# A change to a kernel

A Trainium2 kernel in Tile for eight cores. Each change is traced through the code before it is run; then its result is given, and at the end why.

## The inputs

From the reference program:

~~~python
D_MODEL = 1024
BATCH = 1
SEQ = 256
DEPTH = 1
GRID_W = 64
CTX_LEN = 256
D_MIX = D_MODEL
N_MIXERS = 4
W_GROUP = D_MIX // N_MIXERS
N_SUB = 4
D_SUB = W_GROUP // N_SUB
OFF_A_X = 0
OFF_A_G = W_GROUP
OFF_B = 2 * W_GROUP
OFF_C = 3 * W_GROUP
OFF_D = 4 * W_GROUP
D_IN = 6 * W_GROUP
RG_CONV = 4
RG_C = 8.0
POOL_WINDOWS = (2, 4, 8, 16)
CONF_KERNEL = 31
N_EXPERTS = 32
TOP_K = 4
D_FF = D_MODEL
SWIGLU_LIMIT = 7.0
SWIGLU_ALPHA = 1.702
MOE_BLOCK = 256
EPS = 1e-6
kernel_name = "hybrid_rglru_pool_fourier_conformer_moe_dit"
_first_inputs = setup_float32
_narrow_inputs = setup_float32
~~~

The reference program's inputs, by name, type and shape, before any split over the cores:

~~~text
x: bfloat16 [1, 256, 1024]
c: bfloat16 [1, 1024]
ctx: bfloat16 [1, 256, 1024]
c_ctx: bfloat16 [1024]
w_mod: bfloat16 [1, 1024, 6144]
b_mod: bfloat16 [1, 6144]
norm1_g: bfloat16 [1, 1024]
norm2_g: bfloat16 [1, 1024]
w_in: bfloat16 [1, 1024, 1536]
b_in: bfloat16 [1, 1536]
conv_a_w: bfloat16 [1, 2, 4, 256]
conv_a_b: bfloat16 [1, 2, 256]
w_rg_r: bfloat16 [1, 2, 4, 64, 64]
b_rg_r: bfloat16 [1, 2, 4, 64]
w_rg_i: bfloat16 [1, 2, 4, 64, 64]
b_rg_i: bfloat16 [1, 2, 4, 64]
rg_lambda: bfloat16 [1, 2, 256]
w_pool: bfloat16 [1, 4, 64, 64]
b_pool: bfloat16 [1, 4, 64]
pool_scale: bfloat16 [1, 256]
w_four: bfloat16 [1, 4, 64, 64]
b_four: bfloat16 [1, 4, 64]
conv_d_w: bfloat16 [1, 31, 256]
conv_d_b: bfloat16 [1, 256]
ln_d_g: bfloat16 [1, 256]
ln_d_b: bfloat16 [1, 256]
w_pw: bfloat16 [1, 256, 256]
b_pw: bfloat16 [1, 256]
w_out: bfloat16 [1, 1024, 1024]
b_out: bfloat16 [1, 1024]
w_router: bfloat16 [1, 1024, 32]
b_router: bfloat16 [1, 32]
w_gu: bfloat16 [1, 32, 1024, 2048]
b_gu: bfloat16 [1, 32, 2048]
w_down: bfloat16 [1, 32, 1024, 1024]
b_down: bfloat16 [1, 32, 1024]
final_norm_g: bfloat16 [1024]
~~~

## The kernel

This version passes the check below. Parts that the changes do not touch are left out, as marked.

~~~python
import numpy as np
import ml_dtypes
import concourse.bass as bass
import concourse.tile as tile
from concourse import mybir
BF = mybir.dt.bfloat16
F32 = mybir.dt.float32
AF = mybir.ActivationFunctionType
ALU = mybir.AluOpType
AX = mybir.AxisListType
EPS = 1e-6
ALL8 = [list(range(8))]
C8 = ("core_a", "core_b", "hbm")
C4 = ("core_a", "core_b")
CAP = 128
def input_shard_spec():
    return {
        "w_mod": (None, None, C8),
        "b_mod": (None, C8),
        "conv_a_w": (None, None, None, C4),
        "conv_a_b": (None, None, C4),
        "w_rg_r": (None, None, C4, None, None),
# ... lines 23 to 41 left out
    }
def _pos():
    q = 256
    omega = 1.0 / (10000.0 ** (np.arange(q, dtype=np.float32) / q))
    t = np.arange(256)
    def emb(p):
        ang = p.astype(np.float32)[:, None] * omega[None, :].astype(np.float32)
        return np.concatenate([np.sin(ang), np.cos(ang)], -1)
    return np.concatenate([emb(t // 64), emb(t % 64)], -1).astype(np.float32)
def _bf(a):
    return np.ascontiguousarray(np.asarray(a, dtype=np.float32).astype(ml_dtypes.bfloat16))
def _tiles(a):
    n = a.shape[0] // 128
    return a.reshape(n, 128, -1).transpose(1, 0, 2)
def _consts():
    c = {}
    ps = _pos()
# ... lines 59 to 61 left out
    for g in range(4):
# ... lines 63 to 66 left out
        for i in range(256):
            m[lo[i]:hi[i], i] = 1.0 / (hi[i] - lo[i])
            m[i, i] -= 1.0
        bands.append(_tiles(m))
    c["band"] = _bf(np.stack([bands[p // 2] for p in range(8)]).reshape(8, 128, 512))
    ang = 2 * np.pi * ((t[:, None] * t[None, :]) % 256) / 256
# ... lines 73 to 75 left out
    cc, sc = np.cos(a64) / 8.0, -np.sin(a64) / 8.0
    ident = np.eye(128)
    tri = np.triu(np.ones((128, 128)), 1)
    ones = np.ones((128, 128))
    iota = np.broadcast_to(np.arange(128)[None, :], (128, 128))
    cent = np.concatenate([np.eye(64) - 1 / 64.0] * 2, 0)
    j64 = np.full((128, 64), 1 / 64.0)
    sel = np.zeros((128, 2, 32))
    for p in range(128):
        for n in range(2):
            sel[p, n, 2 * (p % 16) + n] = 1
    sel = sel.reshape(128, 64)
    c["cA"] = _bf(np.concatenate([ident, tri, ones, iota, cent, j64, np.concatenate([cc] * 2, 0),
                                  np.concatenate([sc] * 2, 0), sel], 1))
    pair = np.zeros((128, 128), np.float32)
    for p in range(128):
# ... lines 92 to 96 left out
def kernel(tc, ins, outs):
    nc = tc.nc
    out = outs[0]
    cst = _consts()
    dram = {k: nc.inline_tensor(v, name="k_" + k) for k, v in cst.items()}
    V, S, G, T, SP = nc.vector, nc.scalar, nc.gpsimd, nc.tensor, nc.sync
    pid_v = V.partition_id()
    pid_s = SP.partition_id()
    SET0, SET6 = "exp_and_others", "natural_log_exp_and_others"
    with tc.sbuf_pool(name="per", bufs=1) as per, tc.sbuf_pool(name="wts", bufs=28) as wts:
        ear_cm = tc.sbuf_pool(name="ear", bufs=1)
        ear = ear_cm.__enter__()
        late = []
        def pt(shape, dt, name, tag=None):
            kw = dict(tag=tag) if tag else {}
            return per.tile(shape, dt, name=name, **kw)
        def et(shape, dt, name, tag=None):
            kw = dict(tag=tag) if tag else {}
            return ear.tile(shape, dt, name=name, **kw)
        def lt_(shape, dt, name, tag=None):
            kw = dict(tag=tag) if tag else {}
            return late[0].tile(shape, dt, name=name, **kw)
        rows8 = lambda a: a.rearrange("(k p) -> k p", p=128)
        rowsC = pt([22, 128], BF, "rowsC")
        rowsN = pt([18, 128], BF, "rowsN")
        rowsA = pt([8, 128], BF, "rowsA")
        rowsD = pt([16, 128], BF, "rowsD")
        rowsE = pt([5, 128], BF, "rowsE")
        rowsI = pt([6, 128], BF, "rowsI")
        S.dma_start(out=rowsC[0:8, :], in_=rows8(ins["c"][0, :]))
        cA = pt([128, 832], BF, "cA")
        S.dma_start(out=rowsC[8:16, :], in_=rows8(ins["c_ctx"][:]))
        S.dma_start(out=cA[:], in_=dram["cA"][:, :])
        S.dma_start(out=rowsC[16:22, :], in_=rows8(ins["b_mod"][0, :]))
        S.preload_act_table_set(SET0)
        V.memset(rowsN[:], 0.0)
        V.memset(rowsD[:], 0.0)
        V.memset(rowsE[:], 0.0)
        wrw = pt([128, 2, 64], BF, "wrw")
        G.dma_start(out=rowsA[0:4, :].rearrange("j (d c) -> j d c", d=2), in_=ins["conv_a_w"][0].rearrange("d j c -> j d c"))
        G.dma_start(out=rowsA[4:5, :], in_=ins["conv_a_b"].rearrange("o d c -> o (d c)"))
        G.dma_start(out=rowsA[5:6, :], in_=ins["b_rg_r"].rearrange("o d s c -> o (d s c)"))
        G.dma_start(out=rowsA[6:7, :], in_=ins["b_rg_i"].rearrange("o d s c -> o (d s c)"))
        G.dma_start(out=rowsA[7:8, :], in_=ins["rg_lambda"].rearrange("o d c -> o (d c)"))
        G.dma_start(out=wrw[:, 0, :], in_=ins["w_rg_r"].rearrange("o d s c e -> (o d s c) e"))
        G.dma_start(out=wrw[:, 1, :], in_=ins["w_rg_i"].rearrange("o d s c e -> (o d s c) e"))
        xb = et([128, 2, 1024], BF, "xb")
        cx = et([128, 2, 1024], BF, "cx")
        pos = et([128, 1536], BF, "pos")
        xin = ins["x"][0].rearrange("(n p) d -> n p d", p=128)
        cin = ins["ctx"][0].rearrange("(n p) d -> n p d", p=128)
        wm = ins["w_mod"][0].rearrange("(k p) c -> p k c", p=128)
        wmod = [et([128, 8, 256], BF, f"wmod{i}", tag=f"wm{i}") for i in range(3)]
        SP.dma_start(out=xb[:, 0, :], in_=xin[0])
        SP.dma_start(out=pos[:], in_=dram["pos"][:, :])
        SP.dma_start(out=xb[:, 1, :], in_=xin[1])
        for i in range(3):
            for h in range(2):
                SP.dma_start(out=wmod[i][:, 4 * h:4 * h + 4, :], in_=wm[:, 4 * h:4 * h + 4, 256 * i:256 * i + 256])
        for n in range(2):
            SP.dma_start(out=cx[:, n, :], in_=cin[n])
        win = et([128, 8, 9, 64], BF, "win")
        sub_s = pid_s // 2
        wv = ins["w_in"][0].rearrange("(k p) (g s c) -> p k g s c", p=128, g=6, s=4)
        biv = ins["b_in"].rearrange("o (g s c) -> o g s c", g=6, s=4)
        brow = pt([1, 64], BF, "brow")
        def load_win(i, g):
            SP.dma_start(out=win[:, :, i, :], in_=wv[:, :, g, bass.ds(sub_s, 1), :].rearrange("p k o c -> p k (o c)"))
        gu_t, dn_t = {}, {}
        def wpiece(kind, e, i):
            if kind == "gu":
                src = ins["w_gu"][0, e].rearrange("(k p) (g f c) -> p k g f c", p=128, g=2, f=4)
                for g in range(2):
                    w = wts.tile([128, 8, 256], BF, name=f"gu{e}{i}{g}", tag="w")
                    SP.dma_start(out=w[:], in_=src[:, :, g, i, :])
                    gu_t[e, i, g] = w
            elif e < 3:
                src = ins["w_down"][0, e].rearrange("(f p) n -> p f n", p=128)
                w = wts.tile([128, 2, 1024], BF, name=f"dn{e}{i}", tag="w")
                SP.dma_start(out=w[:], in_=src[:, 2 * i:2 * i + 2, :])
                dn_t[e, i] = w
            else:
                src = ins["w_down"][0, e].rearrange("(f p) n -> p f n", p=128)
                w = wts.tile([128, 8, 256], BF, name=f"dn{e}{i}", tag="w")
                SP.dma_start(out=w[:], in_=src[:, :, 256 * i:256 * i + 256])
                dn_t[e, i] = w
        seq = [("gu", 0, i) for i in range(4)] + [("gu", 1, 0)] + [("dn", 0, i) for i in range(4)]
        for e in (1, 2):
            seq += [("gu", e, i) for i in (1, 2, 3)] + [("gu", e + 1, 0)] + [("dn", e, i) for i in range(4)]
        seq += [("gu", 3, i) for i in (1, 2, 3)] + [("dn", 3, i) for i in range(4)]
        seq = iter(seq)
        def wnext(n=1):
            for _ in range(n):
                s = next(seq, None)
                if s is not None:
                    wpiece(*s)
        load_win(0, 0)
        SP.dma_start(out=rowsN[0:8, :], in_=rows8(ins["norm1_g"][0, :]))
        SP.dma_start(out=rowsI[:, 0:64], in_=biv[:, :, bass.ds(sub_s, 1), :].rearrange("q g o c -> (q g o) c"))
        load_win(7, 5)
        SP.dma_start(out=rowsD[:, 0:64], in_=ins["conv_d_w"][0, 0::2, :])
        SP.dma_start(out=rowsD[0:15, 64:128], in_=ins["conv_d_w"][0, 1::2, :])
        load_win(5, 4)
        load_win(2, 1)
        SP.dma_start(out=rowsE[0:1, 0:64], in_=ins["b_four"].rearrange("o s c -> o (s c)"))
        SP.dma_start(out=rowsE[0:1, 64:128], in_=ins["b_pool"].rearrange("o s c -> o (s c)"))
        load_win(3, 2)
        load_win(4, 3)
        SP.dma_start(out=brow[:], in_=biv[:, 3, bass.ds(sub_s, 1), :].rearrange("q o c -> q (o c)"))
        dft = pt([128, 2, 512], BF, "dft", tag="dft")
        SP.dma_start(out=dft[:], in_=dram["dft"][:, :, :])
        SP.dma_start(out=rowsE[1:2, 64:128], in_=ins["pool_scale"][:, :])
        SP.dma_start(out=rowsE[2:3, 64:128], in_=ins["conv_d_b"][:, :])
        band = pt([128, 2, 256], BF, "band")
        SP.dma_start(out=band[:], in_=dram["band"][bass.ds(pid_s, 1), :, :].rearrange("o p (n t) -> p (o n) t", n=2))
        SP.dma_start(out=rowsE[3:4, 64:128], in_=ins["ln_d_g"][:, :])
        SP.dma_start(out=rowsE[4:5, 64:128], in_=ins["ln_d_b"][:, :])
        wpf = pt([64, 2, 64], BF, "wpf")
        SP.dma_start(out=wpf[:, 0, :], in_=ins["w_pool"][0, 0])
        SP.dma_start(out=wpf[:, 1, :], in_=ins["w_four"][0, 0])
# ... lines 217 to 219 left out
        SP.dma_start(out=wo[0:64, 0::2, :], in_=wov[0:256, :].rearrange("(s c) n -> c s n", s=4))
        SP.dma_start(out=wo[64:128, 0::2, :], in_=wov[256:512, :].rearrange("(s c) n -> c s n", s=4))
        SP.dma_start(out=wo[0:64, 1::2, :], in_=wov[512:768, :].rearrange("(s c) n -> c s n", s=4))
        wnext()
        wod = pt([128, 2, 128], BF, "wod")
        SP.dma_start(out=wod[:], in_=wov[768:1024, :].rearrange("(j p) n -> p j n", p=128))
        wpw = pt([128, 2, 256], BF, "wpw")
        SP.dma_start(out=wpw[:], in_=ins["w_pw"][0].rearrange("(j p) n -> p j n", p=128))
        SP.dma_start(out=rowsN[8:16, :], in_=rows8(ins["norm2_g"][0, :]))
        wnext()
        SP.dma_start(out=rowsN[16:18, :], in_=rows8(ins["b_pw"][0, :]))
        bout = pt([1, 128], BF, "bout")
        SP.dma_start(out=bout[:], in_=ins["b_out"][:, :])
        wr = pt([128, 8, 32], BF, "wr")
        SP.dma_start(out=wr[:], in_=ins["w_router"][0].rearrange("(k p) e -> p k e", p=128))
        wnext()
        br = pt([1, 32], BF, "br")
        SP.dma_start(out=br[:], in_=ins["b_router"][:, :])
        bgr = pt([64, 128], BF, "bgr")
        SP.dma_start(out=bgr[:], in_=ins["b_gu"][0].rearrange("e (j p) -> (e j) p", p=128))
        bdn = pt([4, 1024], BF, "bdn")
        SP.dma_start(out=bdn[:], in_=ins["b_down"][0])
        wnext()
        fg = pt([128, 256], BF, "fg")
        for q in range(4):
            SP.dma_start(out=fg[32 * q:32 * q + 32, :], in_=ins["final_norm_g"][256 * q:256 * q + 256].unsqueeze(0).to_broadcast([32, 256]))
            if q % 2:
                wnext()
        pair = pt([128, 128], F32, "pair")
        SP.dma_start(out=pair[:], in_=dram["pair"][:, :])
        wnext(99)
        ident, tri, ones, iota = cA[:, 0:128], cA[:, 128:256], cA[:, 256:384], cA[:, 384:512]
        cent, j64 = cA[:, 512:576], cA[:, 576:640]
        ccm, scm, sel = cA[0:64, 640:704], cA[0:64, 704:768], cA[:, 768:832].rearrange("p (n m) -> p n m", n=2)
        one1 = ones[0:1, 0:1]
        with tc.psum_pool(name="psf", bufs=2) as ps:
            pA = ps.tile([128, 22], BF, name="pA", tag="tr")
            T.transpose(pA[:], rowsC[:], ident[0:22, 0:22])
            colC = pt([128, 22], F32, "colC")
            V.tensor_copy(colC[:], pA[:])
            sg = pt([128, 16], F32, "sg")
            S.activation(sg[:], colC[:, 0:16], AF.Tanh, scale=0.5)
            cT = pt([128, 2, 8], BF, "cT")
            V.scalar_tensor_tensor(cT[:].rearrange("p a k -> p (a k)"), sg[:], 1.0, colC[:, 0:16], ALU.add, ALU.mult)
            V.tensor_add(xb[:, :, 0:512], xb[:, :, 0:512], pos[:, 0:1024].rearrange("p (n d) -> p n d", n=2))
            V.tensor_add(xb[:, :, 512:1024], xb[:, :, 512:1024], pos[:, 1024:1536].unsqueeze(1).to_broadcast([128, 2, 512]))
            ssq = pt([128, 4], F32, "ssq")
            junk = et([128, 1024], BF, "junk")
# ... lines 268 to 270 left out
            S.preload_act_table_set(SET6)
            S.activation(junk[:], xb[:, 0, :], AF.Square, accum_out=ssq[:, 0:1])
            V.scalar_tensor_tensor(junk2[:], xb[:, 1, :], 1.0, xb[:, 1, :], ALU.mult, ALU.mult, accum_out=ssq[:, 1:2])
            rst = pt([128, 4], F32, "rst")
            S.activation(rst[:, 0:2], ssq[:, 0:2], AF.Ln, scale=1.0 / 1024, bias=epsb[:])
            S.activation(rst[:, 0:2], rst[:, 0:2], AF.Exp, scale=-0.5)
            pM = ps.tile([128, 6, 2], F32, name="pM", tag="mm")
            for j in range(6):
                for k in range(8):
                    T.matmul(pM[:, j, :], lhsT=wmod[j // 2][:, k, 128 * (j % 2):128 * (j % 2) + 128], rhs=cT[:, :, k], start=(k == 0), stop=(k == 7))
            xs = pt([128, 2, 128], BF, "xs")
            V.tensor_copy(xs[:], xb[:, :, bass.ds(pid_v * 128, 128)])
            uT = [et([128, 8, 256], BF, f"xT{a}") for a in range(2)]
            def norm_t(a, n, src, ev):
                V.tensor_scalar(src[:, n, :], src[:, n, :], rst[:, 2 * a + n:2 * a + n + 1], None, ALU.mult)
                pT = ps.tile([128, 8, 128], BF, name="pT", tag="tr")
                for k in range(8):
                    T.transpose(pT[:, k, :], src[:, n, 128 * k:128 * k + 128], ident)
                ev(uT[a][:, :, 128 * n:128 * n + 128], pT[:])
            norm_t(0, 0, xb, S.copy)
            norm_t(0, 1, xb, S.copy)
            modl = pt([128, 6, 2], F32, "modl")
            V.scalar_tensor_tensor(modl[:], pM[:], 0.5, colC[:, 16:22].unsqueeze(2).to_broadcast([128, 6, 2]), ALU.mult, ALU.add)
            modg = pt([128, 8, 12], F32, "modg")
            with tc.collective(replica_groups=ALL8, shared_outs=[modg[:]], sems=1) as cc:
                inc = cc.remote_dma_broadcast_einops(modg[:], modl[:].rearrange("p j a -> p (j a)"), remote_sem=cc.sems[0], repeat="R p f -> S p R f")
                cc.wait_inc(cc.sems[0], inc, acquire=[modg[:]])
            S.activation(junk[:], cx[:, 0, :], AF.Square, accum_out=ssq[:, 2:3])
            V.scalar_tensor_tensor(junk2[:], cx[:, 1, :], 1.0, cx[:, 1, :], ALU.mult, ALU.mult, accum_out=ssq[:, 3:4])
            S.activation(rst[:, 2:4], ssq[:, 2:4], AF.Ln, scale=1.0 / 1024, bias=epsb[:])
            S.activation(rst[:, 2:4], rst[:, 2:4], AF.Exp, scale=-0.5)
            norm_t(1, 0, cx, S.copy)
            norm_t(1, 1, cx, V.tensor_copy)
            pP = ps.tile([128, 8], BF, name="pP", tag="tr")
            T.transpose(pP[:], rowsA[:], ident[0:8, 0:8])
            colA = pt([128, 8], F32, "colA")
            V.tensor_copy(colA[:], pP[:])
            hb2 = pt([128, 2], F32, "hb2")
            V.tensor_scalar(hb2[:], colA[:, 5:7], 0.5, None, ALU.mult)
            sp = pt([128, 4], F32, "sp")
            S.activation(sp[:, 0:1], colA[:, 7:8], AF.Abs)
            S.activation(sp[:, 1:2], sp[:, 0:1], AF.Exp, scale=-1.0)
            S.activation(sp[:, 1:2], sp[:, 1:2], AF.Ln, bias=1.0)
            S.preload_act_table_set(SET0)
            V.tensor_scalar(sp[:, 2:3], colA[:, 7:8], -1.0, 0.0, ALU.mult, ALU.max)
            V.tensor_add(sp[:, 0:1], sp[:, 1:2], sp[:, 2:3])
            V.tensor_scalar(sp[:, 1:2], sp[:, 0:1], -4.0, None, ALU.mult)
            V.tensor_scalar(sp[:, 2:3], sp[:, 0:1], -8.0, None, ALU.mult)
            dga = pt([128, 4, 128], BF, "dga")
            for j in range(4):
                G.tensor_scalar(dga[:, j, :], ident, colA[:, j:j + 1], None, ALU.mult)
            wrg = pt([128, 2, 128], BF, "wrg")
            G.memset(wrg[:], 0.0)
# ... lines 324 to 332 left out
            pI = ps.tile([128, 16], BF, name="pI", tag="tr")
            V.tensor_copy(rowsI[:, 64:128], rowsI[:, 0:64])
            T.transpose(pI[:, 0:6], rowsI[:], ident[0:6, 0:6])
            T.transpose(pI[:, 8:16], rowsN[0:8, :], ident[0:8, 0:8])
            colI = pt([128, 16], F32, "colI")
            V.tensor_copy(colI[:, 0:6], pI[:, 0:6])
# ... lines 339 to 344 left out
            for a in (1, 0):
                V.scalar_tensor_tensor(G1[:, a, :], modv[:, 8:16, a], 1.0, colI[:, 8:16], ALU.add, ALU.mult)
            V.tensor_copy(sh1[:], modv[:, 0:8, :].rearrange("p k a -> p a k"))
            for a in (1, 0):
                for k in range(8):
                    u = uT[a][:, k, :]
                    if k % 8 in (2, 5):
                        S.activation(u, u, AF.Identity, bias=sh1[:, a, k:k + 1], scale=G1[:, a, k:k + 1])
                    elif k % 8 == 7:
                        G.tensor_scalar(u, u, G1[:, a, k:k + 1], sh1[:, a, k:k + 1], ALU.mult, ALU.add)
                    else:
                        V.tensor_scalar(u, u, G1[:, a, k:k + 1], sh1[:, a, k:k + 1], ALU.mult, ALU.add)
            pX = ps.tile([128, 2, 256], F32, name="pX", tag="mm")
            wsl = lambda k, g, w: win[:, k, g:g + w, :].rearrange("p g c -> p (g c)")
            KO = (0, 1, 3, 4, 6, 2, 5, 7)
            for a in (0, 1):
                for i, k in enumerate(KO):
                    T.matmul(pX[:, a, :], lhsT=wsl(k, 0, 2), rhs=uT[1 - a][:, k, :], start=(i == 0), stop=(i == 7))
                S.activation(xa[0:64, a, 4:260], pX[0:64, a, :], AF.Identity, bias=colI[0:64, 0:1])
                V.tensor_scalar(xa[64:128, a, 4:260], pX[64:128, a, ::-1], colI[64:128, 0:1], None, ALU.add)
            pd1 = ps.tile([128, 256], F32, name="pd1", tag="mm")
            pd2 = ps.tile([128, 256], F32, name="pd2", tag="mm")
            for k in range(8):
                T.matmul(pd2[:], lhsT=wsl(k, 7, 2), rhs=uT[0][:, k, :], start=(k == 0), stop=(k == 7))
            sd = pt([128, 256], F32, "sd")
            S.activation(sd[:], pd2[:], AF.Tanh, scale=0.5, bias=hbd[:])
            pcv = ps.tile([128, 2, 256], F32, name="pcv", tag="mc", bufs=1)
            for j in range(4):
                T.matmul(pcv[:], lhsT=dga[:, j, :], rhs=xa[:, :, 1 + j:257 + j], start=(j == 0), stop=(j == 3))
            xcb = pt([128, 512], BF, "xcb")
            S.activation(xcb[:], pcv[:].rearrange("p a t -> p (a t)"), AF.Identity, bias=colA[:, 4:5])
            for k in range(8):
                T.matmul(pd1[:], lhsT=wsl(k, 5, 2), rhs=uT[0][:, k, :], start=(k == 0), stop=(k == 7))
            V.tensor_single_scalar(sd[:], sd[:], 1.0, ALU.add)
            V.scalar_tensor_tensor(vp[0:64, 15:271], pd1[0:64, :], colI[0:64, 4:5], sd[0:64, :], ALU.add, ALU.mult)
            V.scalar_tensor_tensor(vp[64:128, 14:270], pd1[64:128, :], colI[64:128, 4:5], sd[64:128, :], ALU.add, ALU.mult)
            pr = ps.tile([128, 512], F32, name="pr", tag="mm")
            T.matmul(pr[:], lhsT=wrg[:, 0, :], rhs=xcb[:], start=True, stop=True)
            pi = ps.tile([128, 512], F32, name="pi", tag="mm")
            T.matmul(pi[:], lhsT=wrg[:, 1, :], rhs=xcb[:], start=True, stop=True)
            rg = pt([128, 512], F32, "rg")
            ig = pt([128, 512], F32, "ig")
            S.activation(rg[:], pr[:], AF.Tanh, scale=0.5, bias=hb2[:, 0:1])
            a2 = pt([128, 512], F32, "a2")
            av = pt([128, 512], F32, "av")
            S.activation(a2[:], rg[:], AF.Exp, scale=sp[:, 2:3], bias=sp[:, 2:3])
            S.activation(ig[:], pi[:], AF.Tanh, scale=0.5, bias=hb2[:, 1:2])
            pg = ps.tile([64, 256], F32, name="pg", tag="mc", bufs=1)
            for k in range(8):
                T.matmul(pg[:], lhsT=win[:, k, 2, :], rhs=uT[0][:, k, :], start=(k == 0), stop=(k == 7))
            ga = pt([64, 256], F32, "ga")
            V.tensor_scalar(ga[:], pg[:], colI[0:64, 1:2], None, ALU.add)
            g2 = pt([64, 256], F32, "g2")
            V.tensor_mul(g2[:], ga[:], ga[:])
            V.tensor_scalar(g2[:], g2[:], 0.044715, 1.0, ALU.mult, ALU.add)
            V.tensor_mul(g2[:], g2[:], ga[:])
            S.activation(g2[:], g2[:], AF.Tanh, scale=0.7978845608028654)
            S.activation(av[:], rg[:], AF.Exp, scale=sp[:, 1:2], bias=sp[:, 1:2])
            S.preload_act_table_set(SET6)
            V.tensor_single_scalar(a2[:], a2[:], 0.99999994, ALU.min)
            S.activation(a2[:], a2[:], AF.Ln, scale=-1.0, bias=1.0)
            S.activation(a2[:], a2[:], AF.Exp, scale=0.5)
            V.scalar_tensor_tensor(g2[:], g2[:], 1.0, ga[:], ALU.add, ALU.mult)
            V.tensor_scalar(ga[:], g2[:], 0.25, None, ALU.mult)
            V.scalar_tensor_tensor(ig[:], ig[:], 1.0, xcb[:], ALU.add, ALU.mult)
            xbc = pt([128, 2, 128], BF, "xbc")
            pbc = ps.tile([128, 2, 128], F32, name="pbc", tag="mm")
            for n in range(2):
                for k in range(8):
                    T.matmul(pbc[:, n, :], lhsT=uT[0][:, k, 128 * n:128 * n + 128], rhs=win[:, k, 3:5, :], start=(k == 0), stop=False)
                T.matmul(pbc[:, n, 64:128], lhsT=ones[0:1, :], rhs=brow[:], start=False, stop=True)
            S.copy(xbc[:], pbc[:])
            ear_cm.__exit__(None, None, None)
            pQ = ps.tile([128, 24], BF, name="pQ", tag="tr")
            T.transpose(pQ[:, 0:16], rowsD[:], ident[0:16, 0:16])
            T.transpose(pQ[:, 16:21], rowsE[:], ident[0:5, 0:5])
            colB = pt([128, 24], F32, "colB")
            V.tensor_scalar(colB[:, 0:16], pQ[:, 0:16], 0.5, None, ALU.mult)
            V.tensor_copy(colB[:, 16:21], pQ[:, 16:21])
            dg = pt([128, 16, 64], BF, "dg")
            G.tensor_mul(dg[:], cent.unsqueeze(1).to_broadcast([128, 16, 64]), colB[:, 0:16].unsqueeze(2).to_broadcast([128, 16, 64]))
            V.tensor_mul(a2[:], a2[:], ig[:])
            hs = pt([128, 512], F32, "hs")
            V.tensor_tensor_scan(hs[:], av[:], a2[:], 0.0, ALU.mult, ALU.add)
            hb = pt([64, 256], F32, "hb")
            V.tensor_copy(hb[:], hs[64:128, 256:512][:, ::-1])
            snd2 = pt([128, 2, 256], BF, "snd2")
            V.tensor_add(hb[:], hb[:], hs[0:64, 256:512])
            V.tensor_mul(snd2[0:64, 0, :], hb[:], ga[:])
            pv = ps.tile([128, 257], F32, name="pv", tag="mm")
            dbb = pt([128, 1], BF, "dbb")
            V.tensor_copy(dbb[64:128, :], colB[64:128, 18:19])
            T.matmul(pv[64:128, 256:257], lhsT=cent[64:128, :], rhs=dbb[64:128, :], start=True, stop=True)
            for m in range(16):
                T.matmul(pv[64:128, 0:256], lhsT=dg[:, m, :], rhs=vp[:, 2 * m:2 * m + 256], start=(m == 0), stop=(m == 15))
            vb = pt([128, 1], F32, "vb")
            V.tensor_copy(vb[64:128, :], pv[64:128, 256:257])
            vq = pt([128, 256], BF, "vq")
            S.activation(vq[64:128, :], pv[64:128, 0:256], AF.Square, bias=vb[64:128, :])
            vc = pt([128, 256], F32, "vc")
            V.tensor_scalar(vc[64:128, :], pv[64:128, 0:256], vb[64:128, :], None, ALU.add)
            pq = ps.tile([128, 256], F32, name="pq", tag="mm")
            T.matmul(pq[64:128, :], lhsT=j64[64:128, :], rhs=vq[64:128, :], start=True, stop=True)
            vr = pt([128, 256], F32, "vr")
            S.activation(vr[64:128, :], pq[64:128, :], AF.Ln, bias=epsb[64:128, :])
            S.activation(vr[64:128, :], vr[64:128, :], AF.Exp, scale=-0.5)
            V.tensor_mul(vc[64:128, :], vc[64:128, :], vr[64:128, :])
            V.tensor_scalar(vc[64:128, :], vc[64:128, :], colB[64:128, 19:20], colB[64:128, 20:21], ALU.mult, ALU.add)
            V.tensor_single_scalar(vr[64:128, :], vc[64:128, :], -43.0, ALU.max)
            S.activation(vr[64:128, :], vr[64:128, :], AF.Exp, scale=-1.0)
            S.activation(vr[64:128, :], vr[64:128, :], AF.Ln, bias=1.0)
            S.activation(vr[64:128, :], vr[64:128, :], AF.Exp, scale=-1.0)
            pb = ps.tile([64, 256], F32, name="pb", tag="mm")
            for n in range(2):
                T.matmul(pb[:], lhsT=xbc[:, n, 0:64], rhs=band[:, n, :], start=(n == 0), stop=(n == 1))
            pbs = pt([64, 256], BF, "pbs")
            V.tensor_copy(pbs[:], pb[:])
            py = ps.tile([128, 256], F32, name="py", tag="mm")
            T.matmul(py[64:128, :], lhsT=wpf[:, 0, :], rhs=pbs[:], start=True, stop=True)
            V.tensor_scalar(snd2[64:128, 0, :], py[64:128, :], colB[64:128, 16:17], colB[64:128, 17:18], ALU.add, ALU.mult)
            pcw = ps.tile([64, 2, 64], F32, name="pcw", tag="mc", bufs=1)
            T.matmul(pcw[:, 0, :], lhsT=ccm, rhs=wpf[:, 1, :], start=True, stop=True)
            T.matmul(pcw[:, 1, :], lhsT=scm, rhs=wpf[:, 1, :], start=True, stop=True)
            wcs = pt([64, 2, 64], BF, "wcs")
            V.tensor_copy(wcs[:], pcw[:])
            pc = ps.tile([64, 512], F32, name="pc", tag="mm")
            for n in range(2):
                T.matmul(pc[:], lhsT=xbc[:, n, 64:128], rhs=dft[:, n, :], start=(n == 0), stop=(n == 1))
            pcs = pt([64, 512], BF, "pcs")
            S.copy(pcs[:], pc[:])
            pyc = ps.tile([64, 256], F32, name="pyc", tag="mm")
            T.matmul(pyc[:], lhsT=wcs[:, 0, :], rhs=pcs[:, 0:256], start=True, stop=False)
            T.matmul(pyc[:], lhsT=wcs[:, 1, :], rhs=pcs[:, 256:512], start=False, stop=True)
            V.tensor_scalar(snd2[0:64, 1, :], pyc[:], colB[0:64, 16:17], None, ALU.add)
            V.tensor_mul(snd2[64:128, 1, :], vc[64:128, :], vr[64:128, :])
            late_cm = tc.sbuf_pool(name="late", bufs=1)
            late.append(late_cm.__enter__())
            snd = lt_([128, 256], BF, "snd")
            V.tensor_copy(snd[:], snd2[:, bass.ds(pid_v % 2, 1), :].rearrange("p o t -> p (o t)"))
# ... lines 484 to 487 left out
            pN = ps.tile([128, 18], BF, name="pN", tag="tr")
            T.transpose(pN[:], rowsN[:], ident[0:18, 0:18])
            colN = pt([128, 18], F32, "colN")
            V.tensor_copy(colN[:], pN[:])
            G2 = pt([128, 8], F32, "G2")
            V.scalar_tensor_tensor(G2[:], modv[:, 32:40, 0], 1.0, colN[:, 8:16], ALU.add, ALU.mult)
            sh2 = pt([128, 8], F32, "sh2")
            V.tensor_copy(sh2[:], modv[:, 24:32, 0])
# ... lines 496 to 498 left out
            pwT = ps.tile([128, 2, 256], BF, name="pwT", tag="tr")
            for i in range(2):
                for j in range(2):
                    T.transpose(pwT[:, j, 128 * i:128 * i + 128], wpw[:, i, 128 * j:128 * j + 128], ident)
            wpT = lt_([128, 2, 256], BF, "wpT")
            V.tensor_copy(wpT[:], pwT[:])
            pwd = ps.tile([128, 4, 128], F32, name="pwd", tag="mm")
# ... lines 506 to 509 left out
            pbo = ps.tile([128, 1], F32, name="pbo", tag="mm")
# ... lines 511 to 517 left out
            pxs = ps.tile([128, 256], BF, name="pxs", tag="tr")
            for n in range(2):
                T.transpose(pxs[:, 128 * n:128 * n + 128], xs[:, n, :], ident)
            xg = lt_([128, 256], F32, "xg")
            V.tensor_scalar(xg[:], pxs[:], bg[:], None, ALU.add)
            wrs = lt_([128, 32], F32, "wrs")
            V.tensor_copy(wrs[:], wr[:, bass.ds(pid_v, 1), :].rearrange("p o e -> p (o e)"))
# ... lines 525 to 527 left out
            plc = ps.tile([128, 32], F32, name="plc", tag="mm")
            for k in range(8):
                T.matmul(plc[:], lhsT=sh2b[:, k:k + 1].to_broadcast([128, 128]), rhs=wr[:, k, :], start=(k == 0), stop=False)
            T.matmul(plc[:], lhsT=ones[0:1, :], rhs=br[:], start=False, stop=True)
            lgc = lt_([128, 32], F32, "lgc")
            V.tensor_copy(lgc[:], plc[:])
            onef = lt_([128, 1], F32, "onef")
            V.memset(onef[:], 1.0)
            py2 = ps.tile([128, 256], F32, name="py2", tag="mm")
            for r in range(8):
                T.matmul(py2[:], lhsT=wo[:, r, :], rhs=yall[:, r, :], start=(r == 0), stop=(r == 7))
            x2T = lt_([128, 256], F32, "x2T")
            V.scalar_tensor_tensor(x2T[:], py2[:], selc[:, 0:1], xg[:], ALU.mult, ALU.add)
            x2q = lt_([128, 256], F32, "x2q", tag="x2q")
            S.activation(x2q[:], x2T[:], AF.Square)
            x2Tb = lt_([128, 2, 128], BF, "x2Tb")
            V.tensor_copy(x2Tb[:], x2T[:].rearrange("p (t n) -> p n t", n=2))
            plg = ps.tile([128, 2, 33], F32, name="plg", tag="mm")
            px2 = ps.tile([128, 2, 128], BF, name="px2", tag="tr")
            for n in range(2):
                T.matmul(plg[:, n, 0:32], lhsT=x2T[:, n::2], rhs=wrs[:], start=True, stop=True)
                T.matmul(plg[:, n, 32:33], lhsT=x2q[:, n::2], rhs=onef[:], start=True, stop=True)
                T.transpose(px2[:, n, :], x2Tb[:, n, :], ident)
            lgp = lt_([128, 66], F32, "lgp")
            V.tensor_copy(lgp[:], plg[:].rearrange("p n e -> p (n e)"))
            x2p = lt_([128, 256], BF, "x2p")
            S.copy(x2p[:], px2[:].rearrange("p n e -> p (n e)"))
            lga = pt([128, 8, 66], F32, "lga", tag="a2")
            x2a = lt_([128, 8, 256], BF, "x2a", tag="L4b")
            with tc.collective(replica_groups=ALL8, shared_outs=[lga[:], x2a[:]], sems=2) as cc:
# ... lines 558 to 561 left out
            pbg = ps.tile([128, 64], BF, name="pbg", tag="tr")
# ... lines 563 to 568 left out
            for hh in range(2):
                pg2 = ps.tile([128, 512], F32, name="pg2", tag="mm")
# ... lines 571 to 602 left out
            ppos = ps.tile([128, 2, 4], F32, name="ppos", tag="mm")
            T.matmul(ppos[:, 0, :], lhsT=tri, rhs=mkl[:, 0, :], start=True, stop=True)
            T.matmul(ppos[:, 1, :], lhsT=tri, rhs=mkl[:, 1, :], start=True, stop=False)
            T.matmul(ppos[:, 1, :], lhsT=ones, rhs=mkl[:, 0, :], start=False, stop=True)
            S.activation(x2r[:, 0, :, :], x2v[:, 0, :, :], AF.Copy, scale=rs2[:, 0:1])
            V.tensor_scalar(x2r[:, 1, :, :], x2v[:, 1, :, :], rs2[:, 1:2], None, ALU.mult)
            V.tensor_copy(loc[:, :, 2, :], ppos[:])
            P = pt([128, 2, 4, CAP], BF, "P", tag="av")
            for e in range(4):
                for n in range(2):
                    V.tensor_scalar(P[:, n, e, :], iota, loc[:, n, 2, e:e + 1], loc[:, n, 0, e:e + 1], ALU.is_equal, ALU.mult)
            for n in range(2):
                S.activation(ex[:, n, :], lt[:, n, :], AF.Exp, bias=nm[:, n:n + 1])
            xe = lt_([128, 8, 4 * CAP], BF, "xe", tag="L8")
            for h in range(2):
                cs = slice(2 * CAP * h, 2 * CAP * h + 2 * CAP)
                for k in range(8):
                    pe = ps.tile([128, 2 * CAP], F32, name="pe", tag="mm")
                    for n in range(2):
                        T.matmul(pe[:], lhsT=x2r[:, n, k, :], rhs=P[:, n, 2 * h:2 * h + 2, :].rearrange("p e c -> p (e c)"), start=(n == 0), stop=(n == 1))
                    if k % 2 == 0:
                        V.tensor_scalar(xe[:, k, cs], pe[:], G2[:, k:k + 1], sh2[:, k:k + 1], ALU.mult, ALU.add)
                    else:
                        S.activation(xe[:, k, cs], pe[:], AF.Identity, bias=sh2[:, k:k + 1], scale=G2[:, k:k + 1])
            S.preload_act_table_set(SET0)
            for n in range(2):
                V.scalar_tensor_tensor(ex[:, n, :], lt[:, n, :], m8[:, n, 3:4], ex[:, n, :], ALU.is_ge, ALU.mult, accum_out=ss[:, n:n + 1])
            V.reciprocal(ss[:], ss[:])
            PG = pt([128, 2, 4 * CAP + 4], BF, "PG", tag="a2")
# ... lines 632 to 638 left out
            PT = pt([128, 4, 256], BF, "PT", tag="hs")
            GT = lt_([4, 256], BF, "GT")
            for n in range(2):
                ptt = ps.tile([128, 4, 128], BF, name="ptt", tag="tr")
                for e in range(4):
                    T.transpose(ptt[:, e, :], PG[:, n, CAP * e:CAP * e + CAP], ident)
                V.tensor_copy(PT[:, :, 128 * n:128 * n + 128], ptt[:])
                pgt = ps.tile([4, 128], BF, name="pgt", tag="tr")
                T.transpose(pgt[:], PG[:, n, 4 * CAP:], ident)
                V.tensor_copy(GT[:, 128 * n:128 * n + 128], pgt[:])
        ys4 = lt_([128, 2, 2, 512], BF, "ys4", tag="L4a")
# ... lines 650 to 652 left out
        with tc.psum_pool(name="pse", bufs=1) as pse, tc.sbuf_pool(name="act", bufs=2) as actp:
            acc = [pse.tile([128, 512], F32, name=f"acc{i}") for i in range(4)]
            at_t, yb_t = {}, {}
            def gate_up(e, fq):
                if fq == 0:
                    at_t[e] = actp.tile([128, 8, CAP], BF, name="at")
                at = at_t[e]
                pgu = pse.tile([128, 2, 2, CAP], F32, name="pgu", tag="pgu", bufs=2)
# ... lines 661 to 666 left out
                gt = actp.tile([128, 2, CAP], F32, name="gt")
                up = actp.tile([128, 2, CAP], F32, name="up")
                sg2 = actp.tile([128, 2, CAP], F32, name="sg2")
                V.tensor_add(gt[:], pgu[:, 0, :, :], bgb(0))
                V.tensor_single_scalar(gt[:], gt[:], 7.0, ALU.min)
                S.activation(sg2[:], gt[:], AF.Tanh, scale=0.851)
                V.tensor_add(up[:], pgu[:, 1, :, :], bgb(1))
                V.tensor_scalar(up[:], up[:], -7.0, 7.0, ALU.max, ALU.min)
                V.scalar_tensor_tensor(up[:], up[:], 1.0, gt[:], ALU.add, ALU.mult)
                V.scalar_tensor_tensor(at[:, 2 * fq:2 * fq + 2, :], sg2[:], 1.0, up[:], ALU.add, ALU.mult)
            def down(e):
                yp = pse.tile([128, 2, 512], F32, name="yp", tag="yp")
                for f in range(8):
                    for dh in range(2):
                        T.matmul(yp[:, dh, :], lhsT=at_t[e][:, f, :], rhs=dn_t[e, f // 2][:, f % 2, 512 * dh:512 * dh + 512], start=(f == 0), stop=(f == 7))
                yb = actp.tile([128, 1024], BF, name="yb")
                for dh in range(2):
                    V.tensor_mul(yb[:, 512 * dh:512 * dh + 512], yp[:, dh, :], g2r[:, 512 * dh:512 * dh + 512])
                yb_t[e] = yb
            def combine(e):
                for n in range(2):
                    for dh in range(2):
                        T.matmul(acc[2 * n + dh][:], lhsT=PT[:, e, 128 * n:128 * n + 128], rhs=yb_t[e][:, 512 * dh:512 * dh + 512], start=False, stop=False)
# ... lines 690 to 701 left out
            yb = actp.tile([128, 1024], BF, name="yb")
            with tc.collective(replica_groups=ALL8, shared_outs=[yr4[:]], sems=2) as cc:
                for q in range(4):
                    qs = slice(256 * q, 256 * q + 256)
                    hs_ = slice(256 * (q % 2), 256 * (q % 2) + 256)
                    yq = pse.tile([128, 256], F32, name="yq", tag="pgu", bufs=2)
# ... lines 708 to 712 left out
                    if q % 2:
                        h = q // 2
                        S.copy(ysh[h][:, 0, :], acc[h][:])
                        V.tensor_copy(ysh[h][:, 1, :], acc[2 + h][:])
                        inc = cc.remote_dma_broadcast_einops(yrh[h].rearrange("p n d -> p (n d)"), ysh[h].rearrange("p n d -> p (n d)"), remote_sem=cc.sems[h], rearrange="R (S a) f -> S (R a) f")
                pz = pse.tile([128, 256], F32, name="pz", tag="yp")
# ... lines 719 to 723 left out
            for dq in range(4):
                for n in range(2):
                    T.matmul(pz[32 * dq:32 * dq + 32, :], lhsT=sel[:, n, :], rhs=yrh[dq // 2][:, n, 256 * (dq % 2):256 * (dq % 2) + 256], start=False, stop=(n == 1), tile_position=(0, 32 * dq))
            zq = lt_([128, 256], F32, "zq", tag="x2q")
            zs = lt_([128, 1], F32, "zs")
            S.activation(zq[:], pz[:], AF.Square, accum_out=zs[:])
            pzs = pse.tile([128, 1], F32, name="pzs", tag="pgu", bufs=2)
            T.matmul(pzs[:], lhsT=pair[:], rhs=zs[:], start=True, stop=True)
            zr = lt_([128, 1], F32, "zr")
            S.activation(zr[:], pzs[:], AF.Ln, scale=1.0 / 1024, bias=epsb[:])
            S.activation(zr[:], zr[:], AF.Exp, scale=-0.5)
            zo = lt_([128, 256], BF, "zo")
            V.scalar_tensor_tensor(zo[:], pz[:], zr[:], fg[:], ALU.mult, ALU.mult)
        zall = lt_([128, 8, 256], BF, "zall", tag="L8")
        with tc.collective(replica_groups=ALL8, shared_outs=[zall[:]], sems=1) as cc:
            inc = cc.remote_dma_broadcast_einops(zall[:], zo[:], remote_sem=cc.sems[0], repeat="R p f -> S p R f")
            cc.wait_inc(cc.sems[0], inc, acquire=[zall[:]])
        ov = out[0].rearrange("(r m) (q d) -> q m r d", m=32, q=4)
        for q in range(4):
            eng = (SP, S)[q % 2]
            eng.dma_start(out=ov[q], in_=zall[32 * q:32 * q + 32, :, :])
        late_cm.__exit__(None, None, None)
~~~

## The check

Each version is built for the chip and then run in the instruction-level simulator with its race detector on. The run must end, and the outputs must be finite and agree with the reference within bounds. A version can fail by a data race, a semaphore race, a deadlock, NaN or inf, wrong values, a read of memory that it has not written, or a refusal by the build. The simulator fills memory that was never written with NaN and refuses most reads of bytes that still belong to an earlier tile. Tile gives a tile its slot at its first write; tiles of one tag take their slots in the order in which the code first writes them, while other ready work may be reordered; a deadlock over slots is found when the kernel is built.

## Change 1, to the kernel above

~~~diff
--- before.py
+++ after.py
@@ -116,6 +116,15 @@
         def lt_(shape, dt, name, tag=None):
             kw = dict(tag=tag) if tag else {}
             return late[0].tile(shape, dt, name=name, **kw)
+        ms = tc.manual_schedule(engines={mybir.EngineType.Activation})
+        ms.__enter__()
+        SYNC = mybir.DependencyInfo(mybir.DependencyClass.Sync, mybir.DependencyReason.DATA)
+        flight = []
+        def wload(out, in_):
+            d = SP.dma_start(out=out, in_=in_)
+            if len(flight) >= 3:
+                tc.add_manual_dep(d.ins, flight[-3].ins.name, SYNC, reason="bounded weight stream")
+            flight.append(d)
         rows8 = lambda a: a.rearrange("(k p) -> k p", p=128)
         rowsC = pt([22, 128], BF, "rowsC")
         rowsN = pt([18, 128], BF, "rowsN")
@@ -123,10 +132,11 @@
         rowsD = pt([16, 128], BF, "rowsD")
         rowsE = pt([5, 128], BF, "rowsE")
         rowsI = pt([6, 128], BF, "rowsI")
+        identt = pt([128, 128], BF, "identt")
+        cA = pt([128, 704], BF, "cA")
+        S.dma_start(out=identt[:], in_=dram["cA"][:, 0:128])
         S.dma_start(out=rowsC[0:8, :], in_=rows8(ins["c"][0, :]))
-        cA = pt([128, 832], BF, "cA")
         S.dma_start(out=rowsC[8:16, :], in_=rows8(ins["c_ctx"][:]))
-        S.dma_start(out=cA[:], in_=dram["cA"][:, :])
         S.dma_start(out=rowsC[16:22, :], in_=rows8(ins["b_mod"][0, :]))
         S.preload_act_table_set(SET0)
         V.memset(rowsN[:], 0.0)
@@ -153,8 +163,8 @@
         for i in range(3):
             for h in range(2):
                 SP.dma_start(out=wmod[i][:, 4 * h:4 * h + 4, :], in_=wm[:, 4 * h:4 * h + 4, 256 * i:256 * i + 256])
-        for n in range(2):
-            SP.dma_start(out=cx[:, n, :], in_=cin[n])
+            if i < 2:
+                SP.dma_start(out=cx[:, i, :], in_=cin[i])
         win = et([128, 8, 9, 64], BF, "win")
         sub_s = pid_s // 2
         wv = ins["w_in"][0].rearrange("(k p) (g s c) -> p k g s c", p=128, g=6, s=4)
@@ -168,17 +178,17 @@
                 src = ins["w_gu"][0, e].rearrange("(k p) (g f c) -> p k g f c", p=128, g=2, f=4)
                 for g in range(2):
                     w = wts.tile([128, 8, 256], BF, name=f"gu{e}{i}{g}", tag="w")
-                    SP.dma_start(out=w[:], in_=src[:, :, g, i, :])
+                    wload(w[:], src[:, :, g, i, :])
                     gu_t[e, i, g] = w
             elif e < 3:
                 src = ins["w_down"][0, e].rearrange("(f p) n -> p f n", p=128)
                 w = wts.tile([128, 2, 1024], BF, name=f"dn{e}{i}", tag="w")
-                SP.dma_start(out=w[:], in_=src[:, 2 * i:2 * i + 2, :])
+                wload(w[:], src[:, 2 * i:2 * i + 2, :])
                 dn_t[e, i] = w
             else:
                 src = ins["w_down"][0, e].rearrange("(f p) n -> p f n", p=128)
                 w = wts.tile([128, 8, 256], BF, name=f"dn{e}{i}", tag="w")
-                SP.dma_start(out=w[:], in_=src[:, :, 256 * i:256 * i + 256])
+                wload(w[:], src[:, :, 256 * i:256 * i + 256])
                 dn_t[e, i] = w
         seq = [("gu", 0, i) for i in range(4)] + [("gu", 1, 0)] + [("dn", 0, i) for i in range(4)]
         for e in (1, 2):
@@ -200,6 +210,7 @@
         load_win(2, 1)
         SP.dma_start(out=rowsE[0:1, 0:64], in_=ins["b_four"].rearrange("o s c -> o (s c)"))
         SP.dma_start(out=rowsE[0:1, 64:128], in_=ins["b_pool"].rearrange("o s c -> o (s c)"))
+        SP.dma_start(out=cA[:], in_=dram["cA"][:, 128:832])
         load_win(3, 2)
         load_win(4, 3)
         SP.dma_start(out=brow[:], in_=biv[:, 3, bass.ds(sub_s, 1), :].rearrange("q o c -> q (o c)"))
@@ -248,9 +259,9 @@
         pair = pt([128, 128], F32, "pair")
         SP.dma_start(out=pair[:], in_=dram["pair"][:, :])
         wnext(99)
-        ident, tri, ones, iota = cA[:, 0:128], cA[:, 128:256], cA[:, 256:384], cA[:, 384:512]
-        cent, j64 = cA[:, 512:576], cA[:, 576:640]
-        ccm, scm, sel = cA[0:64, 640:704], cA[0:64, 704:768], cA[:, 768:832].rearrange("p (n m) -> p n m", n=2)
+        ident, tri, ones, iota = identt[:], cA[:, 0:128], cA[:, 128:256], cA[:, 256:384]
+        cent, j64 = cA[:, 384:448], cA[:, 448:512]
+        ccm, scm, sel = cA[0:64, 512:576], cA[0:64, 576:640], cA[:, 640:704].rearrange("p (n m) -> p n m", n=2)
         one1 = ones[0:1, 0:1]
         with tc.psum_pool(name="psf", bufs=2) as ps:
             pA = ps.tile([128, 22], BF, name="pA", tag="tr")
@@ -288,7 +299,7 @@
                     T.transpose(pT[:, k, :], src[:, n, 128 * k:128 * k + 128], ident)
                 ev(uT[a][:, :, 128 * n:128 * n + 128], pT[:])
             norm_t(0, 0, xb, S.copy)
-            norm_t(0, 1, xb, S.copy)
+            norm_t(0, 1, xb, V.tensor_copy)
             modl = pt([128, 6, 2], F32, "modl")
             V.scalar_tensor_tensor(modl[:], pM[:], 0.5, colC[:, 16:22].unsqueeze(2).to_broadcast([128, 6, 2]), ALU.mult, ALU.add)
             modg = pt([128, 8, 12], F32, "modg")
@@ -395,15 +406,15 @@
             ga = pt([64, 256], F32, "ga")
             V.tensor_scalar(ga[:], pg[:], colI[0:64, 1:2], None, ALU.add)
             g2 = pt([64, 256], F32, "g2")
-            V.tensor_mul(g2[:], ga[:], ga[:])
-            V.tensor_scalar(g2[:], g2[:], 0.044715, 1.0, ALU.mult, ALU.add)
-            V.tensor_mul(g2[:], g2[:], ga[:])
+            G.tensor_mul(g2[:], ga[:], ga[:])
+            G.tensor_scalar(g2[:], g2[:], 0.044715, 1.0, ALU.mult, ALU.add)
+            G.tensor_mul(g2[:], g2[:], ga[:])
+            S.activation(av[:], rg[:], AF.Exp, scale=sp[:, 1:2], bias=sp[:, 1:2])
             S.activation(g2[:], g2[:], AF.Tanh, scale=0.7978845608028654)
-            S.activation(av[:], rg[:], AF.Exp, scale=sp[:, 1:2], bias=sp[:, 1:2])
             S.preload_act_table_set(SET6)
-            V.tensor_single_scalar(a2[:], a2[:], 0.99999994, ALU.min)
             S.activation(a2[:], a2[:], AF.Ln, scale=-1.0, bias=1.0)
             S.activation(a2[:], a2[:], AF.Exp, scale=0.5)
+            V.tensor_single_scalar(a2[:], a2[:], 0.99999994, ALU.min)
             V.scalar_tensor_tensor(g2[:], g2[:], 1.0, ga[:], ALU.add, ALU.mult)
             V.tensor_scalar(ga[:], g2[:], 0.25, None, ALU.mult)
             V.scalar_tensor_tensor(ig[:], ig[:], 1.0, xcb[:], ALU.add, ALU.mult)
@@ -413,7 +424,7 @@
                 for k in range(8):
                     T.matmul(pbc[:, n, :], lhsT=uT[0][:, k, 128 * n:128 * n + 128], rhs=win[:, k, 3:5, :], start=(k == 0), stop=False)
                 T.matmul(pbc[:, n, 64:128], lhsT=ones[0:1, :], rhs=brow[:], start=False, stop=True)
-            S.copy(xbc[:], pbc[:])
+            V.tensor_copy(xbc[:], pbc[:])
             ear_cm.__exit__(None, None, None)
             pQ = ps.tile([128, 24], BF, name="pQ", tag="tr")
             T.transpose(pQ[:, 0:16], rowsD[:], ident[0:16, 0:16])
@@ -742,4 +753,5 @@
         for q in range(4):
             eng = (SP, S)[q % 2]
             eng.dma_start(out=ov[q], in_=zall[32 * q:32 * q + 32, :, :])
+        ms.__exit__(None, None, None)
         late_cm.__exit__(None, None, None)
~~~

### Trace

1. The diff, in order.
 - Hunk 1 enters `tc.manual_schedule(engines={mybir.EngineType.Activation})` and defines `wload`, which adds a Sync edge from each weight DMA to the one three before it.
 - Hunk 2 splits the constants into `identt` [128,128] and `cA` [128,704], and loads `identt` first on the ScalarE queue.
 - Hunk 3 moves the two `cx` loads into the `wmod` loop.
 - Hunk 4 sends the three weight DMA kinds (pool `wts`, tag "w", 28 slots) through `wload`.
 - Hunk 5 loads `cA` on SP from columns 128:832.
 - Hunk 6 renumbers the views of `cA`.
 - Hunk 7 evacuates one `pT` (tag "tr") with VectorE.
 - Hunk 8 puts three `g2` operations on GpSimd, puts `av` before the Tanh of `g2`, and moves the `min` on `a2` behind Ln and Exp.
 - Hunk 9 evacuates `pbc` (tag "mm") with VectorE.
 - Hunk 10 leaves the manual schedule before `late_cm`.

2. Manual ScalarE order. Can fixing ScalarE to code order form a cycle? A cycle needs a ScalarE instruction waiting on something later in the code, either as data or as a slot.
 - Data at the start: `S.activation(sg[:], colC[:, 0:16], AF.Tanh, scale=0.5)` follows the copy into `colC`, which follows the transpose, which follows the three row loads and `identt`, all earlier.
 - Middle: `S.activation(sd[:], pd2[:], ...)` follows the eight `pd2` matmuls.
 - End: the last output DMAs follow the `zall` wait.

3. Slots under that order. Tag "mm" has two slots, first written in the order `pM`, `pX`, `pd2`, `pd1`, `pr`, `pi`, `pbc`, `pv`.
 - `pd2` takes the slot of `pM`, whose last reader `modl` is earlier.
 - `pd1` takes that of `pX`, whose readers are the `xa` writes, earlier.
 - `pr` takes that of `pd2`, read by the `sd` Tanh, earlier.
 - `pi` takes that of `pd1`, read by the two `vp` writes, earlier.
 - `pbc` takes that of `pr`, read by `rg`; `pv` takes that of `pi`, read by `ig`.
 - Tag "mc" has one slot: `pcv` is read by `xcb` before `pg`, and `pg` by `ga` before `pcw`.
 Every holder listed here finishes before its successor in the code, so for these tags code order on ScalarE is itself a solution. Lines such as 484 to 487 and 558 to 561 are left out, so what engine they use is not visible.

4. `wload`. What does the edge say?
 `tc.add_manual_dep(d.ins, flight[-3].ins.name, SYNC, ...)` runs before `flight.append(d)`. On the first three calls `len(flight)` is 0, 1, 2 and no edge is made. On call 3 the list holds 0, 1, 2 and `flight[-3]` is DMA 0. On call 28 it is DMA 25; on the last, call 47 (32 gate/up pieces plus 16 down pieces make 48), it is DMA 44. The first argument is the later instruction and depends on the named one, the same sense in which `issue_after` draws its edges. All edges point backwards in code.

5. Can the edge meet the slot limit in a cycle? DMA 28 needs a "w" slot released, the first being `gu000`, released by the expert 0 matmuls. Those need DMAs 0 and 1 and nothing at or after 28. Later, DMA 31 needs DMA 28, which lands once its slot is free. The expert order in `seq` is the order of use: gate/up 0, one piece of 1, down 0, and so on. The bodies of `gate_up` are partly left out, but they index `gu_t` per expert. The chain only delays the stream. Waiting on the completion semaphore of DMA i-3 is the ordering the Trainium skill endorses on the DMA page: the full count means the data has landed.

6. The split constant. `dram["cA"]` has widths 128, 128, 128, 128, 64, 64, 64, 64, 64, in total 832. Columns 128:832 are 704, matching the tile. Shifted by 128: `tri` 0:128, `ones` 128:256, `iota` 256:384, `cent` 384:448, `j64` 448:512, `ccm` 512:576, `scm` 576:640, `sel` 640:704. All agree with the new slices. `identt` is written by `S.dma_start(out=identt[:], in_=dram["cA"][:, 0:128])` before the `pA` transpose, its first printed reader. Bytes per partition: 256 + 1408 = 1664, as 832 × 2 was.

7. First read of the later `cA`. Its printed readers are `ones[0:1, :]` in the `pbc` loop, `cent` in `dg` and others, all traced after the load on SP. Tile tracks that write and supplies the wait. Lines 324 to 332 are left out; if they read `one1` or `cent` they also come after.

8. The `cx` loads. With i = 0, 1, 2 and `if i < 2`, rows `cx[:, 0, :]` and `cx[:, 1, :]` are each loaded once from `cin[0]` and `cin[1]`. Nothing is lost; only queue position moves.

9. VectorE evacuations. `ev(uT[a][:, :, 128 * n:128 * n + 128], pT[:])` with `V.tensor_copy` reads bf16 PSUM and writes bf16 SBUF, as `norm_t(1, 1, cx, V.tensor_copy)` does. VectorE may read PSUM at any dtype. `V.tensor_copy(xbc[:], pbc[:])` reads 2 × 128 fp32, one input, and precedes the exit of `ear`.

10. GpSimd on `g2`. The barred memory for that engine is PSUM. `ga` and `g2` are `pt` tiles, fp32 SBUF, 64 partitions; the PSUM operand `pg` is still read by `V.tensor_scalar(ga[:], pg[:], ...)`. The chain square, affine, product is unchanged arithmetic. Each core reads only its own partitions, and Tile orders V to G, G to S. The later rewrite of `ga` by VectorE reads `g2` after the Tanh, so it is ordered behind the GpSimd reads of `ga`.

11. ScalarE order there. `av` reads `rg` and `sp`, both ready, and moves ahead of a Tanh on `g2`; both functions are in the `exp_and_others` set, and both precede `S.preload_act_table_set(SET6)`. No operand is shared.

12. The clamp. Formerly `a2` was held to 0.99999994 before `Ln(1 - a2)`; now Ln meets raw `a2`, and `min` follows the square root. Does Ln meet zero or a negative?
 `a2 = Exp(sp2 * (rg + 1))` with `sp2 = -8 * softplus(-lambda)`, and `rg` a Tanh. For `a2` to round to 1.0 the exponent must be smaller than about 3e-8 in size. With softplus 0.01 the exponent is 0.08 × 2 × sigmoid, so sigmoid would need to be near 2e-7, a gate preactivation near -15. With softplus 1e-4, sigmoid would still need about 2e-5, near -11.
 With an exponent of -0.001, 1 - a2 is about 1e-3, far above fp32 spacing.

13. What if `a2` is exactly 1.0? Ln(0) gives -inf, Exp(0.5 × -inf) gives 0, and the product with `ig` is 0, finite, though an infinity has existed on the way. Only a value above 1 yields NaN, which needs Exp of a nonpositive argument to overshoot near zero. The real exp table carries error up to 165 ULP, so this is a genuine weakness for saturated gates. The range of `rg_lambda` is not printed, so a failure cannot be derived. The late `min` is otherwise inert, since a root of 1 - a2 with a2 above 0 stays at or below about 1.

14. Exit order. `ms.__exit__` precedes `late_cm.__exit__`, and the final S DMAs are inside the manual region. The manual order ends after the last ScalarE instruction.

15. Weighing. No certain fault appears. The riskiest new access is Ln reading the unclamped `a2`; what holds it is `S.activation(a2[:], rg[:], AF.Exp, scale=sp[:, 2:3], bias=sp[:, 2:3])`, whose exponent stays clearly negative for ordinary gates. If that fails, infinity or NaN is the likeliest first symptom; a deadlock from the fixed ScalarE order through unseen lines comes second. The forecast is a pass.

Verdict before the run: it passes the check (chance of passing: 77 in 100).

### Result

The version produced NaN or inf.

~~~text
concourse.bass_interp.WorkerFailure: Worker process crashed during simulation: 1 (exit code 1), 2 (exit code 1), 3 (exit code 1), 4 (exit code 1), 5 (exit code 1), 6 (exit code 1), 7 (exit code 1), 8 (exit code 1)
Worker 1 raised bass_rust.NonfiniteError: dt.float32@a2_552_set:[[512, 128], [1, 512]]_acted has 177 nonfinite elements, 0.27008056640625%
(The other workers' errors are in this exception's `raised`, and on stderr.)
~~~

## Trying a fix

Steps 12 and 13 found it. The message counts 177 nonfinite elements in `a2`, an activation output: 0.27 percent of 128 × 512. `AF.Ln` with `scale=-1.0, bias=1.0` now meets unclamped `a2`. The `ALU.min` to 0.99999994 must run between the first Exp and this Ln.

~~~diff
--- before.py
+++ after.py
@@ -413,7 +413,7 @@
             S.activation(g2[:], g2[:], AF.Tanh, scale=0.7978845608028654)
             S.preload_act_table_set(SET6)
+            V.tensor_single_scalar(a2[:], a2[:], 0.99999994, ALU.min)
             S.activation(a2[:], a2[:], AF.Ln, scale=-1.0, bias=1.0)
             S.activation(a2[:], a2[:], AF.Exp, scale=0.5)
-            V.tensor_single_scalar(a2[:], a2[:], 0.99999994, ALU.min)
             V.scalar_tensor_tensor(g2[:], g2[:], 1.0, ga[:], ALU.add, ALU.mult)
             V.tensor_scalar(ga[:], g2[:], 0.25, None, ALU.mult)
~~~

With `a2` at most 0.99999994, Ln sees at least about 6e-8, so it gives a finite negative number and the root is finite. The clamp needs only the earlier Exp and Tile orders it, so no cycle arises with the manual ScalarE order. No space or count changes. A second fault could sit behind the first, in later code under the manual schedule or the chained weight stream, but none is visible. Chance of passing: 92 in 100.

The patched version passed the check.

The run confirms that the clamp before Ln removes the nonfinite values, and that no second fault in the check lay behind them; the patched version was not run on a chip. The patch cures the fault. It gives up one part of the change, the late place of the `min`, so Ln again waits for VectorE. The clamp could also stand directly after the first Exp into `a2`. The other hunks passed together, and none is proven alone.

## Why change 1 failed

The rule is arithmetic in the code: a correctly rounded fp32 Exp gives exactly 1.0 where its exponent is within about 3e-8 of zero, and `Ln(1 - a2)` then takes Ln(0). The message does not say whether the 177 elements were infinite or NaN; an Exp result above 1 would give Ln a negative argument, and the early clamp removes that case too. Before the change, `V.tensor_single_scalar(a2[:], a2[:], 0.99999994, ALU.min)` stood in front of Ln. The difference 1 - 0.99999994 is about 6e-8, so Ln gave about -16.6 and the root was about 2.4e-4.

The trace in hindsight. Steps 12 and 13 asked the right question and closed it wrongly. Step 12 tested a convenient exponent of -0.001, while its own estimates put the edge at preactivations near -15 or -11. It treated the gate as an exact sigmoid: `rg` is an fp32 Tanh, which rounds to -1 at a preactivation of about -18, and then scale and bias cancel to exponent 0 whatever finite value `sp` holds. The inputs' ranges are not printed, but the constant 0.99999994, the largest fp32 below 1, suggests that the clamp was there for exactly that 1.0.

Step 13 saw the infinity on the way and set it aside because the product is finite; the check fails on NaN or inf met on the way. Step 15 named infinity or NaN as the likeliest first symptom, but rested its pass on "ordinary gates", which nothing printed supports. The deadlock that step 15 held possible does not occur: the manual ScalarE order stands unchanged in the patched version, which was built and passed.

To carry over. When a change moves a clamp past a Ln whose argument is 1 - x, evaluate the Ln at x rounded to exactly 1.0, including through a saturated Tanh, and at x slightly above 1 where the function that makes x is only approximate. A later Exp that turns -inf into 0 does not satisfy a check that refuses the nonfinite activation output before it.
